# A change to a kernel

A Trainium2 kernel in raw Bass. Each change is traced through the code before it is run; then its result is given, and at the end why.

## The inputs

From the reference program:

~~~python
D_MODEL = 1024
BATCH = 1
SEQ = 128
DEPTH = 2
DEC_BATCH = 1
DEC_SEQ = 256
PAST_LEN = 128
GRID_W = 64
FN_WIDTH = D_MODEL // 4
FN_GROUPS = 4
FN_GROUP_DIM = FN_WIDTH // FN_GROUPS
DA_WIDTH = D_MODEL // 2
DA_HEADS = 4
DA_VDIM = DA_WIDTH // DA_HEADS
DA_HALF = DA_VDIM // 2
HG_WIDTH = D_MODEL // 4
HG_HEADS = 4
HG_DK = HG_WIDTH // HG_HEADS
HG_DV = HG_WIDTH // HG_HEADS
MIX_WIDTH = FN_WIDTH + DA_WIDTH + HG_WIDTH
PROJ_WIDTH = FN_WIDTH + 3 * DA_WIDTH + 5 * HG_WIDTH
CHUNK = 64
Q_BLOCK = 128
ROPE_THETA = 10000.0
N_EXPERTS = 64
TOP_K = 8
N_GROUPS = 8
TOPK_GROUPS = 4
D_EXPERT = 128
D_SHARED = 128
ROUTED_SCALE = 2.5
EPS = 1e-6
kernel_name = "hybrid_fnet_diffattn_hgrn2_moe_dit_step"
_drawn_inputs = setup_inputs
def setup_inputs(seed: int = 0) -> dict:
    key = jax.random.key(seed)
    ks = jax.random.split(key, 26)
    def nrm(k, shape, s):
        return jax.random.normal(k, shape, jnp.float32) * s
    return {
        'x_prompt': nrm(ks[0], (BATCH, SEQ, D_MODEL), 1.0),
        'x_sample': nrm(ks[1], (DEC_BATCH, DEC_SEQ, D_MODEL), 1.0),
        'cache_k': nrm(ks[2], (DEC_BATCH, DEPTH, PAST_LEN, DA_HEADS, 2 * DA_HALF), 1.0),
        'cache_v': nrm(ks[3], (DEC_BATCH, DEPTH, PAST_LEN, DA_HEADS, DA_VDIM), 1.0),
        'state_hgrn': nrm(ks[4], (DEC_BATCH, DEPTH, 2, HG_HEADS, HG_DK, HG_DV), 0.5),
        'c': nrm(ks[5], (DEC_BATCH, D_MODEL), 1.0),
        'c_ctx': nrm(ks[6], (D_MODEL,), 1.0),
        'w_ada': nrm(ks[7], (DEPTH, D_MODEL, 6 * D_MODEL), 0.5 * D_MODEL ** -0.5),
        'b_ada': nrm(ks[8], (DEPTH, 6 * D_MODEL), 0.02),
        'norm_g': 1.0 + nrm(ks[9], (DEPTH, 2, D_MODEL), 0.02),
        'w_in': nrm(ks[10], (DEPTH, D_MODEL, PROJ_WIDTH), D_MODEL ** -0.5),
        'w_fourier': nrm(ks[11], (DEPTH, FN_WIDTH, FN_WIDTH), FN_WIDTH ** -0.5),
        'lambdas': nrm(ks[12], (DEPTH, 4, DA_HALF), 0.1),
        'attn_norm_g': 1.0 + nrm(ks[13], (DEPTH, DA_VDIM), 0.02),
        'lower_bounds': nrm(ks[14], (DEPTH, 2, HG_WIDTH), 1.0),
        'hg_norm_g': 1.0 + nrm(ks[15], (DEPTH, HG_DV), 0.02),
        'w_out': nrm(ks[16], (DEPTH, MIX_WIDTH, D_MODEL), MIX_WIDTH ** -0.5),
        'w_router': nrm(ks[17], (DEPTH, D_MODEL, N_EXPERTS), D_MODEL ** -0.5),
        'router_bias': nrm(ks[18], (DEPTH, N_EXPERTS), 0.01),
        'w_gate': nrm(ks[19], (DEPTH, N_EXPERTS, D_MODEL, D_EXPERT), D_MODEL ** -0.5),
        'w_up': nrm(ks[20], (DEPTH, N_EXPERTS, D_MODEL, D_EXPERT), D_MODEL ** -0.5),
        'w_down': nrm(ks[21], (DEPTH, N_EXPERTS, D_EXPERT, D_MODEL), D_EXPERT ** -0.5),
        'ws_gate': nrm(ks[22], (DEPTH, D_MODEL, D_SHARED), D_MODEL ** -0.5),
        'ws_up': nrm(ks[23], (DEPTH, D_MODEL, D_SHARED), D_MODEL ** -0.5),
        'ws_down': nrm(ks[24], (DEPTH, D_SHARED, D_MODEL), D_SHARED ** -0.5),
        'final_g': 1.0 + nrm(ks[25], (D_MODEL,), 0.02),
    }
def setup_inputs(seed=0):
    import zlib
    import numpy as np
    out = dict(_drawn_inputs(seed))
    spreads = {}
    factors = {'state_hgrn': 5.483, 'hg_norm_g': 2.892, 'final_g': 2.779}
    for name, (base, spread) in spreads.items():
        noise = np.random.default_rng([zlib.crc32(name.encode()), seed]).standard_normal(out[name].shape)
        drawn = base * np.exp(spread * noise) if base else spread * noise
        out[name] = jnp.asarray(drawn.astype(out[name].dtype))
    for name, factor in factors.items():
        out[name] = (out[name] * factor).astype(out[name].dtype)
    return out
~~~

## The kernel

This version passes the check below. Parts that the changes do not touch are left out, as marked.

~~~python
from contextlib import ExitStack
import concourse.bass as bass
from concourse import mybir
F32 = mybir.dt.float32
F32R = mybir.dt.float32r
U8 = mybir.dt.uint8
I32 = mybir.dt.int32
U32 = mybir.dt.uint32
ALU = mybir.AluOpType
ACT = mybir.ActivationFunctionType
AX = mybir.AxisListType
P = 128
# ... lines 13 to 18 left out
HALVES = (64, 32, 16, 8)
# ... lines 20 to 31 left out
XSLOT = 7
# ... lines 33 to 37 left out
    out, at = {}, 0
# ... lines 39 to 43 left out
    def __init__(self, sem, start=0, layer=1):
        self.sem, self.start, self.layer = sem, start, layer
    def at(self, l, n):
        return self.start + l * self.layer + n
class InOrder:
    def __init__(self, eng, sem, start, layer, depth):
        self.eng, self.sem, self.start, self.layer, self.depth = eng, sem, start, layer, depth
# ... lines 51 to 59 left out
    def after(self, ins):
        self.n += 1
        ins.then_inc(self.sem, 1)
        self.eng.wait_ge(self.sem, self.base + self.n)
class Banks:
    def __init__(self, banks, full, empty, depth):
        self.banks, self.full_sem, self.empty_sem, self.depth = banks, full, empty, depth
        self.count = {"start": [0] * 8, "layer": [0] * 8, "final": [0] * 8}
        self.uses = {"start": {}, "layer": {}, "final": {}}
        self.turn = 0
    def plan(self, phase, stage, n, bank=None, each=1):
        for i in range(n):
            b = bank[i] if bank is not None else self.turn % 8
            if bank is None:
                self.turn += 1
            self.uses[phase][stage, i] = (b, self.count[phase][b])
            self.count[phase][b] += each
    def plan_one(self, phase, stage, i, bank):
        self.uses[phase][stage, i] = (bank, self.count[phase][bank])
        self.count[phase][bank] += 1
# ... lines 80 to 90 left out
    def claim(self, pe, stage, i=0, more=0):
        b, v = self._at(stage, i, more)
        pe.wait_ge(self.empty_sem[b], v + 1)
        return self.banks[b]
    def filled(self, ins, stage, i=0):
        ins.then_inc(self.full_sem[self.uses[self.phase][stage, i][0]], 1)
    def read(self, eng, stage, i=0, more=0):
        b, v = self._at(stage, i, more + 1)
        eng.wait_ge(self.full_sem[b], v)
        return self.banks[b]
    def emptied(self, ins, stage, i=0):
        ins.then_inc(self.empty_sem[self.uses[self.phase][stage, i][0]], 1)
    def wait_emptied(self, eng, stage, i=0, more=0):
        b, v = self._at(stage, i, more + 1)
        eng.wait_ge(self.empty_sem[b], v + 1)
def trunk_program(nc, T, CF, CM, y_prompt, y_sample, new_k, new_v, new_state):
    DEPTH, _, _, DH, VD = T["cache_k"].shape[1], 0, 0, T["cache_k"].shape[3], T["cache_k"].shape[4]
    D = T["x_prompt"].shape[2]
    NJ = D // P
    NTILE = (T["x_prompt"].shape[1] + T["x_sample"].shape[1]) // P
    TOK = NTILE * P
    SPAN = (slice(0, P), slice(P, TOK))
    DK = VD // 2
    HH, HK = T["state_hgrn"].shape[3], T["state_hgrn"].shape[4]
    HW = HH * HK
    DA = DH * VD
# ... lines 117 to 127 left out
    with ctx:
# ... lines 129 to 155 left out
        h_hi_slot = nc.alloc_sbuf_tensor_at("h_hi_slot", [P, 3 * D], F32, offset=h_hi_at)
# ... lines 157 to 163 left out
        aT = sb("aT", [P, 2, NTILE, 4 * P])
# ... lines 165 to 171 left out
        xT = sb("xT", [P, 2, NJ, P])
        w_lo = [overlay("w_lo0", [P, UNIT], aT_at), overlay("w_lo1", [P, UNIT], xT_at)]
        assert UNIT <= 6 * TOK
        def part(a, b, inner=TOK):
            return work[:, a * TOK:b * TOK].rearrange("p (c t) -> p c t", t=inner)
        hflat = h[:, :, :].rearrange("p j t -> p (j t)")
# ... lines 178 to 181 left out
        masks = sb("masks", [P, len(HALVES) + 2, P], U8)
# ... lines 183 to 194 left out
        hg_g = sb("hg_g", [P, HK])
        lambdas = sb("lambdas", [P, 4, DK])
        lam_init = sb("lam_init", [P, 2])
# ... lines 198 to 200 left out
        cache_k = mixer(DA)
        cache_v = mixer(DA)
        state0 = sb("state0", [P, 4, HK])
        final_g = hflat[:, 0:D]
# ... lines 205 to 209 left out
        qT = mixer(DH, TOK)
        kT = mixer(DH, KEYS)
        val = mixer(NTILE, DA)
        k_rows = mixer(DA)
        rot_t = mixer(2, 256)
        lam_p = sb("lam_p", [P, 2, DK])
        lam_s = sb("lam_s", [P, 2])
        neg_lam = sb("neg_lam", [P, 1])
        top = sb("top", [P, 2, 2])
# ... lines 219 to 234 stand in the diff
        gate_o = mixer(NTILE, HW)
        kk = part(6, 10, 2 * HW)
        kkT = hflat[:, 0:4 * TOK].rearrange("p (g t) -> p g t", g=4)
        cum = hflat[:, 4 * TOK:8 * TOK].rearrange("p (g t) -> p g t", g=4)
        qdec = big[:, 2 * TOK:6 * TOK].rearrange("p (g t) -> p g t", g=4)
        kdec = logf[:, :, :].rearrange("p i f -> p (i f)")[:, 0:4 * HW].rearrange("p (g f) -> p g f", g=4)
        diff = part(0, 4)
        inverse = part(2, 4)
        key_side = work[:, 4 * TOK:8 * TOK].rearrange("p (a c t) -> p a c t", a=2, c=2)
        query_side = work[:, 8 * TOK:12 * TOK].rearrange("p (a c t) -> p a c t", a=2, c=2)
        st_out = sb("st_out", [P, 4, HK])
        st_mid = sb("st_mid", [P, 4, HK])
        ho_sq = big[:, 6 * TOK:8 * TOK].rearrange("p (i f) -> p i f", i=NTILE)
        ho_r = sb("ho_r", [P, 2, NTILE * HH])
        edge = sb("edge", [P, 4])
        tick = sb("tick", [P, 1])
        at = [0]
        def scratch(*shape):
# ... lines 253 to 257 left out
            assert at[0] <= 8 * TOK
# ... lines 259 to 277 left out
        of_unit = xT[:, :, :, :].rearrange("p a j s -> p (a j s)")[:, 0:NTILE * TOP_K * NUNITS].rearrange("p (k u) -> p k u", u=NUNITS)
# ... lines 279 to 284 left out
        sil_shared, act_shared = part(8, 9)[:, 0, :], part(9, 10)[:, 0, :]
# ... lines 286 to 297 left out
        sums_dram = nc.dram_tensor("sums_scratch", (TOK * TOP_K, D), F32, kind="Internal").ap()
        banks = Banks([ctx.enter_context(nc.psum_tensor(f"bank{b}", [P, 512], F32)) for b in range(8)],
                      [sem(f"bank{b}_full") for b in range(8)], [sem(f"bank{b}_empty") for b in range(8)], DEPTH)
        CUTS = len(HALVES)
        NLEV = CUTS + 2
        banks.plan("start", "xT", 2 * NTILE)
        banks.turn = 0
# ... lines 305 to 332 stand in the diff
        for stage, n in (("out", NJ), ("ms2", 1), ("ada5", 2), ("router", 1),
                         ("hr", 2 * NTILE), ("modT5", 2)):
            banks.plan("layer", stage, n)
        banks.plan("layer", "sh", 2, [7, 0])
        banks.plan("layer", "places", 1, [6])
        banks.plan("layer", "ranks", 1, [7])
        banks.plan("layer", "ysh", 2 * NTILE, [0, 1, 2, 3, 4, 5])
        banks.plan("layer", "owner", 1, [7])
        banks.plan("layer", "table", 1, [6])
        for stage, b in (("XTa", 0), ("XTb", 1), ("GU", 2), ("AT", 3), ("Ya", 4), ("Yb", 5)):
            banks.plan("layer", stage, 1, [b], each=NUNITS)
        banks.plan("layer", "yT", 2 * NTILE, [6, 7, 0, 1, 2, 3])
        banks.plan("final", "rows", 2 * NTILE)
# ... lines 346 to 373 left out
        rope_done = Signal(sem("rope_done"))
# ... lines 375 to 378 left out
        lam_exp = Signal(sem("lam_exp"))
        ecum_ready = Signal(sem("ecum_ready"))
        qdec_ready = Signal(sem("qdec_ready"))
        kdec_ready = Signal(sem("kdec_ready"))
        diff_ready = Signal(sem("diff_ready"), 0, NLEV)
        fac_ready = Signal(sem("fac_ready"), 0, NLEV)
        pairs_summed = Signal(sem("pairs_summed"))
        pair_ready = Signal(sem("pair_ready"), 0, NLEV)
# ... lines 387 to 389 left out
        ntop_ready = Signal(sem("ntop_ready"), 0, NU)
        wts_ready = Signal(sem("wts_ready"), 0, NU)
# ... lines 392 to 459 left out
        def load_slot(i):
            s, turn = i % XSLOT, i // XSLOT
# ... lines 462 to 512 left out
        def _(sp):
# ... lines 514 to 521 left out
            for l in range(DEPTH):
                banks.enter("layer", l)
                for b, (_, parts) in enumerate(fixed):
                    slot_released(sp, l, b)
                    for j, n, at, src in parts:
                        dst = ring[:, b % NSLOT, at:at + j * n].rearrange("p (j n) -> p j n", j=j)
                        sp.dma_start(dst, src(l)).then_inc(slot_full[b % NSLOT], 16)
                def load_owner(i, w):
                    dst, full, _ = load_slot(i)
                    sources = (w_gate_all, w_up_all, w_down_all)
                    if w < E:
                        e = sp.value_load(owner_i[0:1, w:w + 1], min_val=0, max_val=E - 1)
                        for k, src in enumerate(sources):
                            sp.dma_start(dst[:, k * D:(k + 1) * D], src[bass.ds(e + l * E, 1)].rearrange("o p n -> (o p) n")).then_inc(full, 16)
# ... lines 536 to 561 left out
        def _(pool):
# ... lines 563 to 571 left out
            for l in range(DEPTH):
# ... lines 573 to 586 left out
                ):
                    pool.dma_start(dst, src).then_inc(params_in, 16)
# ... lines 589 to 595 left out
                banks.wait_emptied(pool, "st", 0)
# ... lines 597 to 599 left out
                for i, src in enumerate((T["ws_gate"][l].rearrange("(p j) f -> p (j f)", j=NJ),
                                         T["ws_up"][l].rearrange("(p j) f -> p (j f)", j=NJ), T["ws_down"][l])):
                    pool.dma_start(w_shared[:, i * D:(i + 1) * D], src).then_inc(shared_in, 16)
# ... lines 603 to 627 left out
        def _(pe):
            mm = nc.tensor.matmul
# ... lines 630 to 647 left out
            for l in range(DEPTH):
# ... lines 649 to 671 left out
                def modulation_turned(m):
                    for c in range(2):
                        banks.wait_emptied(pe, f"ada{m}", c)
                    for half in range(2):
                        bk = banks.claim(pe, f"modT{m}", half)
                        for j in range(4):
                            last = tr(bk[:, j * P:(j + 1) * P], mod_rows[:, m % 2, 4 * half + j:D:NJ], ident)
                        banks.filled(last, f"modT{m}", half)
# ... lines 680 to 706 left out
                def token_major(stage, n, units):
                    per = NJ // len(units)
                    for k, u in enumerate(units):
                        w = [part[:, :].rearrange("p (j n) -> p j n", j=per) for part in unit_in(u)]
                        for t in range(NTILE):
# ... lines 712 to 714 left out
                            cols = slice(t * P, (t + 1) * P)
# ... lines 716 to 744 left out
                for stage, src in (("rotq", qT), ("rotk", kT)):
                    for i in range(2):
                        bk = banks.claim(pe, stage, i)
                        for a in range(2):
                            banks.wait_emptied(pe, "q" if src is qT else "k", 2 * i + a)
# ... lines 750 to 761 left out
                for c in range(2):
                    bk = banks.claim(pe, "zT", c)
                    for k, name in enumerate(("c_chan", "s_chan")):
                        banks.wait_emptied(pe, "four1", 2 * c + k)
                        last = mm(bk[:, 0:TOK], const(name), four1[:, 2 * c + k, :], start=(k == 0), stop=(k == 1))
                    banks.filled(last, "zT", c)
                for c in range(2):
                    bk = banks.claim(pe, "fnT", c)
                    for k in range(2):
                        banks.wait_emptied(pe, "zT", k)
                        last = mm(bk[:, 0:TOK], w_four[:, k, c * P:(c + 1) * P], zT[:, k, :], start=(k == 0), stop=(k == 1))
                    banks.filled(last, "fnT", c)
                pe.wait_ge(kk_ready.sem, kk_ready.at(l, 1))
                for g in range(4):
                    bk = banks.claim(pe, "kkT", g)
                    for t in range(NTILE):
                        last = tr(bk[:, t * P:(t + 1) * P], kk[:, t, g * P:(g + 1) * P], ident)
                    banks.filled(last, "kkT", g)
                pe.wait_ge(logf_ready.sem, logf_ready.at(l, 1))
                for g in range(4):
                    bk = banks.claim(pe, "cum", g)
                    for t in range(NTILE):
                        last = mm(bk[:, t * P:(t + 1) * P], logf[:, t, g * P:(g + 1) * P], const("tri_f" if g < 2 else "tri_b"),
                                  start=True, stop=True)
                    banks.filled(last, "cum", g)
                for i, tiles in enumerate(((0, 0), (1, 2))):
                    bk = banks.claim(pe, "past", i)
                    for d, t in enumerate(tiles):
                        last = mm(bk[:, d * HW:(d + 1) * HW], const("past_f" if d == 0 else "past_b"),
# ... lines 791 to 825 stand in the diff
                            v = hv[:, t, hd * HK:(hd + 1) * HK]
                            last = mm(out, aT[:, 0, t, hd * P:(hd + 1) * P], v, start=True, stop=(t == 0))
                            if t > 0:
                                for d in range(2):
# ... lines 830 to 839 stand in the diff
                        for m in range(2):
                            bk = banks.claim(pe, "sc", 2 * u + m)
                            r = slice(m * DK, (m + 1) * DK)
                            last = mm(bk[:, 0:keys.stop - keys.start], qT[r, hd, t * P:(t + 1) * P], kT[r, hd, keys],
                                      start=True, stop=True)
                            banks.filled(last, "sc", 2 * u + m)
                    if 2 <= u < NU + 2:
                        v = u - 2
                        bk = banks.claim(pe, "wT", v)
                        pe.wait_ge(wts_ready.sem, wts_ready.at(l, v + 1))
                        for i in range(1 if UNITS[v][0] == 0 else 3):
                            last = tr(bk[:, i * P:(i + 1) * P], wts[:, v % 2, i * P:(i + 1) * P], ident)
                        banks.filled(last, "wT", v)
                    if u >= 3:
# ... lines 854 to 860 stand in the diff
                            last = mm(obk[:, hd * P:(hd + 1) * P], wT[:, v % 2, i * P:(i + 1) * P], src[:, hd * VD:(hd + 1) * VD],
# ... lines 862 to 867 stand in the diff
                    pe.wait_ge(anorm_ready.sem, anorm_ready.at(l, 1))
                    for hd in range(DH):
                        last = tr(bk[:, hd * P:(hd + 1) * P], att[:, t, hd * P:(hd + 1) * P], ident)
                    banks.filled(last, "oT", t)
                pe.wait_ge(hnorm_ready.sem, hnorm_ready.at(l, 1))
                for c in range(2):
                    bk = banks.claim(pe, "hgT", c)
                    for t in range(NTILE):
                        last = tr(bk[:, t * P:(t + 1) * P], gate_o[:, t, c * P:(c + 1) * P], ident)
                    banks.filled(last, "hgT", c)
                modulation_turned(4)
                for c in range(2):
                    banks.wait_emptied(pe, "fnT", c)
# ... lines 881 to 883 left out
                def square_summed(j):
                    if j == 0:
                        banks.claim(pe, "ms2")
                    pe.wait_ge(squared.sem, squared.at(l, 2 + j))
                    bk = banks.banks[banks.uses["layer"]["ms2", 0][0]]
                    ins = mm(bk[:, 0:TOK], ones[:, :], squares[:, j, :], start=(j == 0), stop=(j == NJ - 1))
                    if j == NJ - 1:
                        banks.filled(ins, "ms2")
# ... lines 892 to 972 left out
                def up(n):
                    for half in range(2):
                        _, full, level = expert_slot(n, half)
                        pe.wait_ge(full, level(l))
# ... lines 977 to 1026 left out
        def _(act_e):
# ... lines 1028 to 1035 left out
            def squares_of_x(state):
                act_e.wait_ge(x_ready.sem, state)
                af(squares, x[:, :, :], ACT.Square).then_inc(squared.sem, 1)
# ... lines 1039 to 1041 left out
            def rows_of_modulation(m):
                if m >= 2:
                    banks.read(act_e, f"modT{m - 2}", 1)
                for c in range(2):
                    bk = banks.read(act_e, f"ada{m}", c)
                    banks.emptied(af(mod_rows[:, m % 2, c * 512:(c + 1) * 512], bk[:, :], ACT.Copy), f"ada{m}", c)
            for l in range(DEPTH):
                order.enter("layer", l)
                banks.enter("layer", l)
                def split(units):
                    for u in units:
# ... lines 1053 to 1055 left out
                        af(w_hi[u % 2][:, :], unit_src(u), ACT.Copy).then_inc(w_hi_ready.sem, 1)
                def h_high(nth):
                    for j in range(NJ):
                        act_e.wait_ge(h_ready.sem, h_ready.at(l, (nth - 1) * NJ + j + 1))
                        af(h_hi[:, j, :], h[:, j, :], ACT.Copy).then_inc(h_hi_ready.sem, 1)
# ... lines 1061 to 1097 left out
                banks.emptied(af(k_rows[:, :], bk[:, :], ACT.Copy), "k_rows")
                bk = banks.read(act_e, "ckT")
                banks.emptied(af(kT[:, :, TOK:KEYS], bk[:, :].rearrange("p (a t) -> p a t", a=DH), ACT.Copy), "ckT")
                act_e.wait_ge(fgate_ready.sem, fgate_ready.at(l, 1))
                af(logf[:, :, :], logf[:, :, :], ACT.Ln).then_inc(logf_ready.sem, 1)
                for i in range(4):
                    bk = banks.read(act_e, "four1", i)
                    banks.emptied(af(four1[:, i, :], bk[:, 0:TOK], ACT.Copy), "four1", i)
                for c in range(2):
                    bk = banks.read(act_e, "zT", c)
                    banks.emptied(af(zT[:, c, :], bk[:, 0:TOK], ACT.Copy), "zT", c)
                for c in range(2):
                    bk = banks.read(act_e, "fnT", c)
                    banks.emptied(af(mixT[:, c, :], bk[:, 0:TOK], ACT.Copy), "fnT", c)
                for g in range(4):
                    bk = banks.read(act_e, "kkT", g)
                    banks.emptied(af(kkT[:, g, :], bk[:, 0:TOK], ACT.Copy), "kkT", g)
                for g in range(4):
                    bk = banks.read(act_e, "cum", g)
                    banks.emptied(af(cum[:, g, :], bk[:, 0:TOK], ACT.Copy), "cum", g)
                banks.read(act_e, "past", 1)
                for i in range(2):
                    bk = banks.read(act_e, "past", i)
                    banks.emptied(af(kdec[:, 2 * i:2 * i + 2, :], bk[:, :], ACT.Exp), "past", i)
                for g in range(4):
                    banks.wait_emptied(act_e, "cum", g)
# ... lines 1124 to 1132 stand in the diff
                        for d in range(2):
                            dv = flat(diff[:, 2 * d:2 * d + 2, :]).rearrange("p (b w) -> p b w", w=2 * w)
                            early, late = (-1.0, 1.0) if d == 0 else (1.0, -1.0)
                            af(dv[:, :, 0:w], dv[:, :, 0:w], ACT.Exp, scale=early)
                            last = af(dv[:, :, w:2 * w], dv[:, :, w:2 * w], ACT.Exp, scale=late)
                    else:
# ... lines 1139 to 1151 stand in the diff
                        for m in range(2):
                            bk = banks.read(act_e, "sc", 2 * u + m)
                            ins = af(prob[:, u % 2, m, 0:nk], bk[:, 0:nk], ACT.Exp, bias=ntop[:, u % 2, m:m + 1],
                                     scale=SCALE, accum_out=den[:, u % 2, m:m + 1])
                            banks.emptied(ins, "sc", 2 * u + m)
                    if 2 <= u < NU + 2:
                        v = u - 2
                        nk = P if UNITS[v][0] == 0 else 3 * P
                        bk = banks.read(act_e, "wT", v)
                        banks.emptied(af(wT[:, v % 2, 0:nk], bk[:, 0:nk], ACT.Copy), "wT", v)
                    if u >= 3 and UNITS[u - 3][1] == DH - 1:
# ... lines 1163 to 1169 stand in the diff
                rows_of_modulation(4)
                for t in range(NTILE):
                    bk = banks.read(act_e, "oT", t)
                    banks.emptied(af(mixT[:, 2:6, t * P:(t + 1) * P], bk[:, :].rearrange("p (a t) -> p a t", a=DH), ACT.Copy), "oT", t)
                for c in range(2):
                    bk = banks.read(act_e, "hgT", c)
                    banks.emptied(af(mixT[:, 6 + c, :], bk[:, 0:TOK], ACT.Copy), "hgT", c)
                for j in range(NJ):
                    banks.wait_emptied(act_e, "out", j)
                    af(squares[:, j, :], x[:, j, :], ACT.Square).then_inc(squared.sem, 1)
                root_of_mean("ms2")
                rows_of_modulation(5)
                bk = banks.read(act_e, "router")
                banks.emptied(af(score[:, :, :].rearrange("p i e -> p (i e)"), bk[:, 0:NTILE * E], ACT.Sigmoid), "router")
                for i in range(2 * NTILE):
                    bk = banks.read(act_e, "hr", i)
                    banks.emptied(af(x_rows[:, i // 2, (i % 2) * 512:(i % 2 + 1) * 512], bk[:, :], ACT.Copy), "hr", i)
                bk = banks.read(act_e, "sh", 0)
                banks.emptied(af(sil_shared, bk[:, 0:TOK], ACT.Silu), "sh", 0)
                for i in range(0, 2 * NTILE):
# ... lines 1190 to 1192 left out
                    banks.emptied(af(y_sum[:, i // 2, (i % 2) * 512:(i % 2 + 1) * 512], bk[:, :], ACT.Copy), "ysh", i)
                def rows_turned(n):
                    bk = banks.read(act_e, "XTa", 0, n)
                    banks.emptied(af(xT[:, n % 2, 0:4, :].rearrange("p j s -> p (j s)"), bk[:, :], ACT.Copy), "XTa")
# ... lines 1197 to 1226 left out
        def _(dve):
            tt, ts, stt = nc.vector.tensor_tensor, nc.vector.tensor_scalar, nc.vector.scalar_tensor_tensor
            copy, red = nc.vector.tensor_copy, nc.vector.tensor_reduce
# ... lines 1230 to 1240 left out
            copy(scond_wide[:, :, 0:2], scond[:, :, :]).then_inc(scond_spread, 1)
            after(tt(kk[:, 0, :], lb_all[:, 0, :], lb_all[:, 1, :], ALU.max))
            tt(kk[:, 1:3, :], lb_all[:, :, :], kk[:, 0, :].unsqueeze(1).broadcast_to([P, 2, 2 * HW]), ALU.subtract).then_inc(lb_diff, 1)
# ... lines 1244 to 1255 left out
            def modulation(m):
                for half in range(2):
                    bk = banks.read(dve, f"modT{m}", half)
                    parts = bk[:, :].rearrange("p (j g s) -> p j s g", j=4, g=4)[:, :, 0:2, :]
                    banks.emptied(red(mod[:, m, 4 * half:4 * half + 4, :], parts, AX.X, ALU.add), f"modT{m}", half)
                for half in range(2):
                    banks.wait_emptied(dve, f"modT{m}", half)
                after(tt(mod[:, m, :, :], mod[:, m, :, :], b_ada[:, m, :].unsqueeze(2).broadcast_to([P, NJ, 2]), ALU.add))
# ... lines 1264 to 1286 left out
            for l in range(DEPTH):
# ... lines 1288 to 1304 left out
                red(lam_s[:, :], lam_p[:, :, :], AX.X, ALU.add).then_inc(lam_sum.sem, 1)
# ... lines 1306 to 1321 left out
                after(tt(logf[:, :, :], logf[:, :, :], over_tiles(lb[:, :]), ALU.add))
                ts(logf[:, :, :], logf[:, :, :], LOG_DECAY_FLOOR, None, ALU.max).then_inc(fgate_ready.sem, 1)
                tt(kk[:, :, :], kk[:, :, :], over_tiles(om[:, :]), ALU.mult).then_inc(kk_ready.sem, 1)
                over_heads = lambda ap: ap.unsqueeze(1).broadcast_to([P, 2, TOK - P])
                for stage, dst in (("rotq", qT), ("rotk", kT)):
                    for i in range(2):
                        heads = dst[:, 2 * i:2 * i + 2, P:TOK]
                        bk = banks.read(dve, stage, i)
                        banks.emptied(tt(rot_t[:, :, :], bk[:, :].rearrange("p (a t) -> p a t", a=2), over_heads(const("sin")), ALU.mult), stage, i)
                        after(tt(heads, heads, over_heads(const("cos")), ALU.mult))
                        banks.wait_emptied(dve, stage, i)
                        last = tt(heads, heads, rot_t[:, :, :], ALU.add)
                        if stage == "rotk" and i == 1:
                            last.then_inc(rope_done.sem, 1)
                        else:
                            after(last)
                for i, tiles in enumerate(((0, 0), (1, 2))):
                    banks.wait_emptied(dve, "past", i)
                    for d, t in enumerate(tiles):
                        last = tt(kdec[:, 2 * i + d, :], kdec[:, 2 * i + d, :], kk[:, t, d * HW:(d + 1) * HW], ALU.mult)
                last.then_inc(kdec_ready.sem, 1)
                dve.wait_ge(ecum_ready.sem, ecum_ready.at(l, 1))
                copy(edge[:, 0:2], qdec[:, 0:2, 2 * P - 1])
                after(copy(edge[:, 2:4], qdec[:, 2:4, 2 * P]))
                qd = qdec[:, :, :].rearrange("p (d c) t -> p d (c t)", d=2)
                tt(qd, qd, hqT[:, :, :].rearrange("p c t -> p (c t)").unsqueeze(1).broadcast_to([P, 2, 2 * TOK]), ALU.mult)\
                    .then_inc(qdec_ready.sem, 1)
# ... lines 1349 to 1363 stand in the diff
                    nb = 2 * TOK // (2 * w)
                    for k, d in enumerate(range(2) if n < CUTS else (n - CUTS,)):
                        cd = blocks(cum[:, 2 * d:2 * d + 2, :])
# ... lines 1367 to 1374 stand in the diff
                        w = HALVES[n]
                        half = lambda ap, k, w=w: flat(ap).rearrange("p (b w) -> p b w", w=2 * w)[:, :, k * w:(k + 1) * w]
                        for k in range(2):
                            tt(half(ks, k), half(kkT[:, 2 * k:2 * k + 2, :], k), half(diff[:, 2 * k:2 * k + 2, :], k), ALU.mult)
                            o = 1 - k
                            last = tt(half(qs, k), half(hqT[:, :, :], k), half(diff[:, 2 * o:2 * o + 2, :], k), ALU.mult)
                    else:
                        d = n - CUTS
                        tt(flat(qs), flat(hqT[:, :, :]), flat(diff[:, 0:2, :]), ALU.mult)
                        last = tt(flat(ks), flat(kkT[:, 2 * d:2 * d + 2, :]), flat(inverse), ALU.mult)
                    last.then_inc(pair_ready.sem, 1)
                    if n + 1 < NLEV:
                        dve.wait_ge(pair_ready.sem, pair_ready.at(l, n + 1))
                        less_middle(n + 1)
                    if n == 0:
# ... lines 1390 to 1412 stand in the diff
                            bk = banks.read(dve, "sc", 2 * u + m)
# ... lines 1414 to 1420 stand in the diff
                            banks.wait_emptied(dve, "sc", 2 * v + m)
                        after(nc.vector.reciprocal(rden[:, v % 2, :], den[:, v % 2, :]))
                        after(tt(rden[:, v % 2, 1:2], rden[:, v % 2, 1:2], neg_lam[:, :], ALU.mult))
                        if v >= 2:
                            banks.read(dve, "wT", v - 2)
# ... lines 1426 to 1438 stand in the diff
                after(nc.vector.reciprocal(ho_r[:, 0, :], ho_r[:, 1, :]))
                after(tt(heads_a(att[:, :, :]), heads_a(att[:, :, :]), att_r[:, 0, :].unsqueeze(2).broadcast_to([P, NTILE * DH, VD]), ALU.mult))
                tt(heads_a(att[:, :, :]), heads_a(att[:, :, :]), attn_g[:, :].unsqueeze(1).broadcast_to([P, NTILE * DH, VD]), ALU.mult)\
                    .then_inc(anorm_ready.sem, 1)
                after(tt(heads_h(ho[:, :, :]), heads_h(ho[:, :, :]), ho_r[:, 0, :].unsqueeze(2).broadcast_to([P, NTILE * HH, HK]), ALU.mult))
                after(tt(heads_h(ho[:, :, :]), heads_h(ho[:, :, :]), hg_g[:, :].unsqueeze(1).broadcast_to([P, NTILE * HH, HK]), ALU.mult))
                tt(gate_o[:, :, :], gate_o[:, :, :], ho[:, :, :], ALU.mult).then_inc(hnorm_ready.sem, 1)
                modulation(4)
# ... lines 1447 to 1452 left out
                after(tt(biased[:, :, :], score[:, :, :], r_bias[:, :].unsqueeze(1).broadcast_to([P, NTILE, E]), ALU.add))
# ... lines 1454 to 1459 left out
                other = gs.unsqueeze(2).broadcast_to([P, NTILE, NG, NG])
                own = gs.unsqueeze(3).broadcast_to([P, NTILE, NG, NG])
# ... lines 1462 to 1464 left out
                after(tt(cmp_b[:, :, :], cmp_b[:, :, :], const("tie").unsqueeze(1).broadcast_to([P, NTILE, NG * NG]), ALU.mult))
# ... lines 1466 to 1596 left out
                def mixed_in(t):
                    s, cols = (0 if t == 0 else 1), slice(t * P, (t + 1) * P)
# ... lines 1599 to 1628 left out
def shape_constants(depth):
# ... lines 1630 to 1650 left out
    row, col = (t // 64)[None, :] * inv[:, None], (t % 64)[None, :] * inv[:, None]
# ... lines 1652 to 1661 left out
    masks = [f | b for f, b in zip(fwd[:-1], bwd[:-1])] + [fwd[-1], bwd[-1]]
# ... lines 1663 to 1665 left out
def kernel(**inputs):
# ... lines 1667 to 1671 left out
    depth, past, heads, kd = arrays["cache_k"].shape[1:]
    arrays["const_f"], arrays["const_m"], arrays["lam_init"] = shape_constants(depth)
    T = {name: nc.dram_tensor("in_" + name, a.shape, mybir.dt.from_np(a.dtype), kind="ExternalInput").ap()
# ... lines 1675 to 1683 left out
~~~

## The check

Each version is built for the chip and then run in the instruction-level simulator with its race detector on. The run must end, and the outputs must be finite and agree with the reference within bounds. A version can fail by a data race, a semaphore race, a deadlock, NaN or inf, wrong values, a read of memory that it has not written, or a refusal by the build. The simulator fills memory that was never written with NaN and refuses most reads of bytes that still belong to an earlier tile. The race detector takes semaphore waits and drains, with what follows from them, as order. Queue order serves between TensorE's matmuls and transposes, except in the row-tile case below; on another engine it does not order a compute instruction's write after an earlier compute instruction's read, whatever the distance. It also counts as data races, when nothing orders them, two engines on one PSUM bank and 32-partition quadrant, reads included; two matmuls from different row tiles of one tiling mode into one bank and quadrant; and two Pool instructions in which different Q7 cores both read or both write the same 16 partitions, the cores being counted from each operand's start partition. A wait on an engine's compute instruction covers its earlier compute instructions. Most reads of SBUF or PSUM bytes last written under another tensor's name are refused, padding included.

## Change 1, to the kernel above

~~~diff
--- before.py
+++ after.py
@@ -219,16 +219,17 @@
         ntop = sb("ntop", [P, 2, 2])
         den = sb("den", [P, 2, 2])
         rden = sb("rden", [P, 2, 2])
-        prob = hflat[:, 0:4 * TOK].rearrange("p (a m t) -> p a m t", a=2, m=2)
-        wts = hflat[:, 4 * TOK:6 * TOK].rearrange("p (a t) -> p a t", a=2)
-        wT = hflat[:, 6 * TOK:8 * TOK].rearrange("p (a t) -> p a t", a=2)
+        prob = h_hi_slot[:, 0:4 * TOK].rearrange("p (a m t) -> p a m t", a=2, m=2)
+        wts = h_hi_slot[:, 4 * TOK:6 * TOK].rearrange("p (a t) -> p a t", a=2)
+        wT = h_hi_slot[:, 6 * TOK:8 * TOK].rearrange("p (a t) -> p a t", a=2)
         logf = mixer(NTILE, 2 * HW)
-        att = logf
+        x_flat = xT[:, :, :, :].rearrange("p a j s -> p (a j s)")
+        att = x_flat[:, 0:NTILE * DA].rearrange("p (i f) -> p i f", i=NTILE)
+        att_sq = x_flat[:, NTILE * DA:NTILE * DA + DA]
         att_r = sb("att_r", [P, 2, NTILE * DH])
         u_fn = mixer(NTILE, FN)
         ho = u_fn
         four1 = part(0, 4)
-        att_sq = part(0, 4, DA)
         zT = part(4, 6)
         hqT = mixer(2, TOK)
         hv = mixer(NTILE, HW)
@@ -305,28 +306,32 @@
         for stage, n in (("ada0", 2), ("ms1", 1), ("modT0", 2), ("ada1", 2), ("modT1", 2),
                          ("ada2", 2), ("q", DH), ("k", DH), ("modT2", 2), ("v", NTILE), ("fn", NTILE), ("hq", 2),
                          ("hif", NTILE), ("hbg", NTILE), ("k_rows", 1), ("ckT", 1), ("rotq", 2), ("rotk", 2),
-                         ("four1", 4), ("zT", 2), ("fnT", 2), ("kkT", 4), ("cum", 4), ("past", 2), ("ada3", 2)):
+                         ("four1", 4), ("zT", 2), ("fnT", 2), ("kkT", 4), ("cum", 4), ("past", 2)):
             banks.plan("layer", stage, n)
-        for use in range(2 * NTILE * NLEV):
-            if use == 2 * NTILE:
-                banks.plan("layer", "modT3", 2)
-            banks.plan_one("layer", "lev", use, banks.turn % 8)
-            banks.turn += 1
-        for stage, n in (("st", 2), ("ho", 2)):
-            banks.plan("layer", stage, n)
+        banks.plan("layer", "ada3", 2, [0, 1])
+        banks.plan("layer", "modT3", 2, [2, 3])
+        banks.plan("layer", "lev", 4 * NLEV, [4, 5, 6, 7] * NLEV)
+        banks.plan("layer", "st", 2, [4, 5])
+        banks.plan("layer", "ho", 2, [6, 7])
         UNITS = [(t, hd) for t in range(NTILE) for hd in range(DH)]
         NU = len(UNITS)
-        ring6 = 0
+        ring3 = 0
         for u in range(NU + 3):
             if u < NU:
                 for m in range(2):
-                    banks.plan_one("layer", "sc", 2 * u + m, ring6 % 6)
-                    ring6 += 1
+                    banks.plan_one("layer", "sc", 2 * u + m, ring3 % 3)
+                    ring3 += 1
             if 2 <= u < NU + 2:
-                banks.plan_one("layer", "wT", u - 2, ring6 % 6)
-                ring6 += 1
+                banks.plan_one("layer", "wT", u - 2, ring3 % 3)
+                ring3 += 1
             if u >= 3 and UNITS[u - 3][1] == 0:
-                banks.plan_one("layer", "o", UNITS[u - 3][0], 6 + UNITS[u - 3][0] % 2)
+                banks.plan_one("layer", "o", UNITS[u - 3][0], 3)
+        LEVEL_PARTS = [((0, 1), 0), ((0, 1), 1), ((2,), 0), ((2,), 1)]
+        STEPS = [("level", 0), ("level", 1), ("unit", 0), ("unit", 1), ("level", 2), ("unit", 2), ("unit", 3), ("level", 3),
+                 ("unit", 4), ("unit", 5), ("level", 4), ("unit", 6), ("unit", 7), ("level", 5), ("unit", 8), ("unit", 9),
+                 ("states", 0), ("unit", 10), ("heads", 0), ("unit", 11), ("heads", 1), ("unit", 12), ("heads", 2),
+                 ("unit", 13), ("unit", 14)]
+        assert sorted(k for what, k in STEPS if what == "unit") == list(range(NU + 3))
         banks.turn = 0
         for stage, n in (("ada4", 2), ("oT", NTILE), ("hgT", 2), ("modT4", 2)):
             banks.plan("layer", stage, n)
@@ -791,35 +796,36 @@
                                   logf[:, t, d * HW:(d + 1) * HW], start=True, stop=True)
                     banks.filled(last, "past", i)
                 modulation_product(3)
-                for n in range(NLEV):
-                    if n == 1:
-                        modulation_turned(3)
+                def level(n):
                     ka, qa = key_side[:, n % 2, :, :], query_side[:, n % 2, :, :]
                     pe.wait_ge(pair_ready.sem, pair_ready.at(l, n + 1))
-                    for t in range(NTILE):
-                        for odd in range(2):
-                            use = (n * NTILE + t) * 2 + odd
-                            bk = banks.claim(pe, "lev", use)
-                            r = slice(HK * odd, HK * (odd + 1))
+                    for k, (tiles, odd) in enumerate(LEVEL_PARTS):
+                        bk = banks.claim(pe, "lev", 4 * n + k)
+                        r = slice(HK * odd, HK * (odd + 1))
+                        for i, t in enumerate(tiles):
                             for c in range(2):
-                                last = mm(bk[:, c * P:(c + 1) * P], ka[r, c, t * P:(t + 1) * P],
+                                last = mm(bk[:, (2 * i + c) * P:(2 * i + c + 1) * P], ka[r, c, t * P:(t + 1) * P],
                                           qa[r, c, t * P:(t + 1) * P], start=True, stop=True)
-                            banks.filled(last, "lev", use)
-                pe.wait_ge(kdec_ready.sem, kdec_ready.at(l, 1))
-                for i, tiles in enumerate(((0, 0), (1, 2))):
-                    bk = banks.claim(pe, "st", i)
-                    for d, t in enumerate(tiles):
-                        for a in range(2):
-                            last = mm(bk[:, (2 * d + a) * P:(2 * d + a + 1) * P], kdec[:, 2 * i + d, a * P:(a + 1) * P],
-                                      hv[:, t, a * P:(a + 1) * P], start=True, stop=True)
-                    banks.filled(last, "st", i)
-                pe.wait_ge(qdec_ready.sem, qdec_ready.at(l, 1))
-                pe.wait_ge(pairs_summed.sem, pairs_summed.at(l, 1))
-                banks.wait_emptied(pe, "st", 1)
-                for odd in range(2):
-                    bk = banks.claim(pe, "ho", odd)
-                    r = slice(HK * odd, HK * (odd + 1))
-                    for t in range(NTILE):
+                        banks.filled(last, "lev", 4 * n + k)
+                def states():
+                    pe.wait_ge(kdec_ready.sem, kdec_ready.at(l, 1))
+                    for i, tiles in enumerate(((0, 0), (1, 2))):
+                        bk = banks.claim(pe, "st", i)
+                        for d, t in enumerate(tiles):
+                            for a in range(2):
+                                last = mm(bk[:, (2 * d + a) * P:(2 * d + a + 1) * P], kdec[:, 2 * i + d, a * P:(a + 1) * P],
+                                          hv[:, t, a * P:(a + 1) * P], start=True, stop=True)
+                        banks.filled(last, "st", i)
+                def heads(t):
+                    if t == 0:
+                        pe.wait_ge(qdec_ready.sem, qdec_ready.at(l, 1))
+                        pe.wait_ge(pairs_summed.sem, pairs_summed.at(l, 1))
+                        banks.wait_emptied(pe, "st", 1)
+                    for odd in range(2):
+                        if t == 0:
+                            banks.claim(pe, "ho", odd)
+                        bk = banks.banks[banks.uses["layer"]["ho", odd][0]]
+                        r = slice(HK * odd, HK * (odd + 1))
                         for c in range(2):
                             hd = 2 * c + odd
                             out = bk[:, (2 * t + c) * HK:(2 * t + c + 1) * HK]
@@ -830,10 +836,12 @@
                                     src = state0 if (t == 1) == (d == 0) else st_mid
                                     last = mm(out, qdec[r, 2 * d + c, t * P:(t + 1) * P], src[r, 2 * d + c, :],
                                               start=False, stop=(d == 1))
-                    banks.filled(last, "ho", odd)
-                pe.wait_ge(rope_done.sem, rope_done.at(l, 1))
-                banks.wait_emptied(pe, "ckT")
-                for u in range(NU + 3):
+                        if t == NTILE - 1:
+                            banks.filled(last, "ho", odd)
+                def unit(u):
+                    if u == 0:
+                        pe.wait_ge(rope_done.sem, rope_done.at(l, 1))
+                        banks.wait_emptied(pe, "ckT")
                     if u < NU:
                         t, hd = UNITS[u]
                         keys = slice(0, P) if t == 0 else slice(P, KEYS)
@@ -854,7 +862,8 @@
                         v = u - 3
                         t, hd = UNITS[v]
                         if hd == 0:
-                            obk = banks.claim(pe, "o", t)
+                            banks.claim(pe, "o", t)
+                        obk = banks.banks[banks.uses["layer"]["o", t][0]]
                         banks.wait_emptied(pe, "wT", v)
                         srcs = [val[:, 0, :]] if t == 0 else [val[:, 1, :], val[:, 2, :], cache_v[:, :]]
                         for i, src in enumerate(srcs):
@@ -862,6 +871,17 @@
                                       start=(i == 0), stop=(i == len(srcs) - 1))
                         if hd == DH - 1:
                             banks.filled(last, "o", t)
+                for what, k in STEPS:
+                    if what == "level":
+                        level(k)
+                        if k == 0:
+                            modulation_turned(3)
+                    elif what == "unit":
+                        unit(k)
+                    elif what == "states":
+                        states()
+                    else:
+                        heads(k)
                 modulation_product(4)
                 for t in range(NTILE):
                     bk = banks.claim(pe, "oT", t)
@@ -1124,9 +1144,7 @@
                 af(qdec[:, :, :], cum[:, :, :], ACT.Exp).then_inc(ecum_ready.sem, 1)
                 act_e.wait_ge(lam_sum.sem, lam_sum.at(l, 1))
                 af(lam_s[:, :], lam_s[:, :], ACT.Exp).then_inc(lam_exp.sem, 1)
-                for n in range(NLEV):
-                    if n == 2:
-                        rows_of_modulation(3)
+                def level(n):
                     act_e.wait_ge(diff_ready.sem, diff_ready.at(l, n + 1))
                     if n < CUTS:
                         w = HALVES[n]
@@ -1139,13 +1157,14 @@
                         after(af(inverse, diff[:, 0:2, :], ACT.Exp, scale=-1.0))
                         last = af(diff[:, 0:2, :], diff[:, 0:2, :], ACT.Exp)
                     last.then_inc(fac_ready.sem, 1)
-                for odd in range(2):
-                    bk = banks.read(act_e, "ho", odd)
-                    src = bk[:, 0:6 * HK].rearrange("p (i a d) -> p i a d", i=NTILE, a=2)
-                    of_heads = lambda ap: ap.rearrange("p i (a b d) -> p i a b d", a=2, b=2)[:, :, :, odd, :]
-                    af(of_heads(ho[:, :, :]), src, ACT.Copy)
-                    banks.emptied(af(of_heads(ho_sq), src, ACT.Square), "ho", odd)
-                for u in range(NU + 3):
+                def heads_taken():
+                    for odd in range(2):
+                        bk = banks.read(act_e, "ho", odd)
+                        src = bk[:, 0:6 * HK].rearrange("p (i a d) -> p i a d", i=NTILE, a=2)
+                        of_heads = lambda ap: ap.rearrange("p i (a b d) -> p i a b d", a=2, b=2)[:, :, :, odd, :]
+                        af(of_heads(ho[:, :, :]), src, ACT.Copy)
+                        banks.emptied(af(of_heads(ho_sq), src, ACT.Square), "ho", odd)
+                def unit(u):
                     if u < NU:
                         nk = P if UNITS[u][0] == 0 else KEYS - P
                         act_e.wait_ge(ntop_ready.sem, ntop_ready.at(l, u + 1))
@@ -1163,7 +1182,19 @@
                         t = UNITS[u - 3][0]
                         bk = banks.read(act_e, "o", t)
                         af(att[:, t, :], bk[:, :], ACT.Copy)
-                        banks.emptied(af(att_sq[:, t, :], bk[:, :], ACT.Square), "o", t)
+                        for hd in range(DH):
+                            cols = slice(hd * P, (hd + 1) * P)
+                            last = af(att_sq[:, cols], bk[:, cols], ACT.Square, accum_out=att_r[:, 0, t * DH + hd:t * DH + hd + 1])
+                        banks.emptied(last, "o", t)
+                for what, k in STEPS:
+                    if what == "level":
+                        level(k)
+                        if k == 0:
+                            rows_of_modulation(3)
+                    elif what == "unit":
+                        unit(k)
+                    elif what == "heads" and k == NTILE - 1:
+                        heads_taken()
                 act_e.wait_ge(sums_ready.sem, sums_ready.at(l, 1))
                 af(att_r[:, 1, :], att_r[:, 0, :], ACT.Sqrt, bias=eps_t[:, :], scale=1.0 / VD)
                 af(ho_r[:, 1, :], ho_r[:, 0, :], ACT.Sqrt, bias=eps_t[:, :], scale=1.0 / HK).then_inc(roots_ready.sem, 1)
@@ -1349,15 +1380,14 @@
                 def masked(n):
                     d = 1 if n == NLEV - 1 else 0
                     if n > 0:
-                        banks.wait_emptied(dve, "lev", 2 * NTILE * n - 1)
-                    for t in range(NTILE):
-                        for odd in range(2):
-                            use = (n * NTILE + t) * 2 + odd
-                            bk = banks.read(dve, "lev", use)
+                        banks.wait_emptied(dve, "lev", 4 * n - 1)
+                    for k, (tiles, odd) in enumerate(LEVEL_PARTS):
+                        bk = banks.read(dve, "lev", 4 * n + k)
+                        for i, t in enumerate(tiles):
                             ins = nc.vector.copy_predicated(aT[:, d, t, :].rearrange("p (a b t) -> p a b t", a=2, b=2)[:, :, odd, :],
                                                             masks[:, n, :].unsqueeze(1).broadcast_to([P, 2, P]),
-                                                            bk[:, 0:2 * P].rearrange("p (a t) -> p a t", a=2))
-                            banks.emptied(ins, "lev", use)
+                                                            bk[:, 2 * i * P:(2 * i + 2) * P].rearrange("p (a t) -> p a t", a=2))
+                        banks.emptied(ins, "lev", 4 * n + k)
                 def less_middle(n):
                     w = HALVES[n] if n < CUTS else BASE // 2
                     blocks = lambda ap: flat(ap).rearrange("p (b w) -> p b w", w=2 * w)
@@ -1367,8 +1397,7 @@
                         at = w - 1 if d == 0 else w
                         last = tt(blocks(diff[:, 2 * k:2 * k + 2, :]), cd, cd[:, :, at:at + 1].broadcast_to([P, nb, 2 * w]), ALU.subtract)
                     last.then_inc(diff_ready.sem, 1)
-                less_middle(0)
-                for n in range(NLEV):
+                def level(n):
                     dve.wait_ge(fac_ready.sem, fac_ready.at(l, n + 1))
                     ks, qs = key_side[:, n % 2, :, :], query_side[:, n % 2, :, :]
                     if n < CUTS:
@@ -1390,23 +1419,20 @@
                         dve.wait_ge(aT_zero.sem, aT_zero.at(l, 1))
                     else:
                         masked(n - 1)
-                    if n == 1:
-                        modulation(3)
-                masked(NLEV - 1)
-                banks.wait_emptied(dve, "lev", 2 * NTILE * NLEV - 1)
-                tt(aT[:, 0, :, :], aT[:, 0, :, :], aT[:, 1, :, :], ALU.add).then_inc(pairs_summed.sem, 1)
-                bk = banks.read(dve, "st", 0)
-                sv = bk[:, :].rearrange("p (g n) -> p g n", g=4)
-                copy(st_out[0:HK, :, :], sv[0:HK, :, 0:HK])
-                banks.emptied(copy(st_out[HK:P, :, :], sv[HK:P, :, HK:P]), "st", 0)
-                after(tt(st_mid[:, :, :], state0[:, :, :], edge[:, :].unsqueeze(2).broadcast_to([P, 4, HK]), ALU.mult))
-                bk = banks.read(dve, "st", 1)
-                sv = bk[:, :].rearrange("p (g n) -> p g n", g=4)
-                tt(st_mid[0:HK, :, :], st_mid[0:HK, :, :], sv[0:HK, :, 0:HK], ALU.add)
-                banks.emptied(tt(st_mid[HK:P, :, :], st_mid[HK:P, :, :], sv[HK:P, :, HK:P], ALU.add), "st", 1)
-                dve.wait_ge(lam_exp.sem, lam_exp.at(l, 1))
-                after(stt(neg_lam[:, :], lam_s[:, 1:2], lam_s[:, 0:1], lam_init[:, 0:1], ALU.subtract, ALU.subtract))
-                for u in range(NU + 1):
+                def states():
+                    masked(NLEV - 1)
+                    banks.wait_emptied(dve, "lev", 4 * NLEV - 1)
+                    tt(aT[:, 0, :, :], aT[:, 0, :, :], aT[:, 1, :, :], ALU.add).then_inc(pairs_summed.sem, 1)
+                    bk = banks.read(dve, "st", 0)
+                    sv = bk[:, :].rearrange("p (g n) -> p g n", g=4)
+                    copy(st_out[0:HK, :, :], sv[0:HK, :, 0:HK])
+                    banks.emptied(copy(st_out[HK:P, :, :], sv[HK:P, :, HK:P]), "st", 0)
+                    after(tt(st_mid[:, :, :], state0[:, :, :], edge[:, :].unsqueeze(2).broadcast_to([P, 4, HK]), ALU.mult))
+                    bk = banks.read(dve, "st", 1)
+                    sv = bk[:, :].rearrange("p (g n) -> p g n", g=4)
+                    tt(st_mid[0:HK, :, :], st_mid[0:HK, :, :], sv[0:HK, :, 0:HK], ALU.add)
+                    banks.emptied(tt(st_mid[HK:P, :, :], st_mid[HK:P, :, :], sv[HK:P, :, HK:P], ALU.add), "st", 1)
+                def unit(u):
                     if u < NU:
                         nk = P if UNITS[u][0] == 0 else KEYS - P
                         for m in range(2):
@@ -1414,7 +1440,7 @@
                             last = red(top[:, u % 2, m:m + 1], bk[:, 0:nk], AX.X, ALU.max)
                         after(last)
                         ts(ntop[:, u % 2, :], top[:, u % 2, :], -SCALE, None, ALU.mult).then_inc(ntop_ready.sem, 1)
-                    if u >= 1:
+                    if 1 <= u <= NU:
                         v = u - 1
                         nk = P if UNITS[v][0] == 0 else KEYS - P
                         for m in range(2):
@@ -1426,13 +1452,24 @@
                         after(ts(wts[:, v % 2, 0:nk], prob[:, v % 2, 0, 0:nk], rden[:, v % 2, 0:1], None, ALU.mult))
                         stt(wts[:, v % 2, 0:nk], prob[:, v % 2, 1, 0:nk], rden[:, v % 2, 1:2], wts[:, v % 2, 0:nk], ALU.mult, ALU.add)\
                             .then_inc(wts_ready.sem, 1)
+                dve.wait_ge(lam_exp.sem, lam_exp.at(l, 1))
+                after(stt(neg_lam[:, :], lam_s[:, 1:2], lam_s[:, 0:1], lam_init[:, 0:1], ALU.subtract, ALU.subtract))
+                less_middle(0)
+                for what, k in STEPS:
+                    if what == "level":
+                        level(k)
+                        if k == 1:
+                            modulation(3)
+                    elif what == "unit":
+                        unit(k)
+                    elif what == "states":
+                        states()
                 for t in range(NTILE):
                     banks.wait_emptied(dve, "o", t)
                 for odd in range(2):
                     banks.wait_emptied(dve, "ho", odd)
                 heads_a = lambda ap: ap.rearrange("p i (a d) -> p (i a) d", a=DH)
                 heads_h = lambda ap: ap.rearrange("p i (a d) -> p (i a) d", a=HH)
-                red(att_r[:, 0, :], heads_a(att_sq), AX.X, ALU.add)
                 red(ho_r[:, 0, :], heads_h(ho_sq[:, :, :]), AX.X, ALU.add).then_inc(sums_ready.sem, 1)
                 dve.wait_ge(roots_ready.sem, roots_ready.at(l, 1))
                 nc.vector.reciprocal(att_r[:, 0, :], att_r[:, 1, :])
~~~

### Trace

1. Hunks in order.
   - Buffers: `prob`, `wts`, `wT` move from `hflat` to `h_hi_slot`. `att` leaves `logf` for `x_flat` (a view of `xT`). `att_sq` leaves `work` for the tail of `xT` and shrinks to one tile.
   - Plan: `ada3` on banks 0,1; `modT3` on 2,3; `lev` 24 uses on 4-7; `st` 4,5; `ho` 6,7; `sc`/`wT` on a ring of 0-2; `o` on 3. New lists are `LEVEL_PARTS` and `STEPS`.
   - PE, ACT and DVE: the loops become `level`, `states`, `heads`, `unit`, called in `STEPS` order.
   - ACT: the squares of `o` use `accum_out` into `att_r`, and DVE's `red(att_r…)` goes.
   - DVE: `masked` takes two tiles from one bank, and `neg_lam` moves before `less_middle(0)`.

2. Sizes. TOK = 384, D = 1024, NJ = 8. `h_hi_slot` holds 3*D = 3072 floats per partition, and `wT` ends at 8*TOK = 3072, an exact fit. `xT` holds 2*8*128 = 2048; `att` takes 3*512 = 1536 and `att_sq` 512, also exact. Neither overruns, and no SBUF is added.

3. Who else owns `h_hi_slot`? `h_high` writes `h_hi` on ACT, and PE reads it in the projections. The first `prob` write is ACT `unit(0)`, behind `ntop_ready` at 1, which DVE raises after `banks.read(dve, "sc", …)`. PE issues that `sc` matmul after the projections, and a wait on it covers them. DVE's first `wts` write, in `unit(1)`, follows the same reads. Afterwards PE's reads of `wT` precede `o` filled, ACT reads `o`, and DVE waits for `o` emptied before anything later. Every read of `prob[…0:nk]`, `wts` and `wT` is of bytes written under `h_hi_slot` in the same unit. The slot is the size of one expert's three matrices; its loads in `load_owner` need `owner_i`, which a router result must supply. The lines that place `w_shared` and gate its load (597 to 599) are left out, so only the printed order is judged.

4. `att` shares bytes with `w_lo1`. PE's reads of `w_lo1` belong to `token_major` and its neighbours, all before `four1`. ACT first writes `att` in `unit(6)` after `o` 0 is filled, later on PE. The printed ACT code after the heads has no split for `out`. DVE and PE then read only the 1536 columns written under `xT`. `of_unit` and the expert rows come after the router. Since `kdec` is a view of `logf`, `att` had to leave it once units precede `states`; it has.

5. `att_sq` is rewritten for each tile. Is that ordered? The four writes of one tile are disjoint 128-column slices. Between tiles, `o` t+1 is claimed on bank 3 only after `banks.emptied(last, "o", t)`, and ACT reads it only once filled, so a semaphore chain stands between. Nobody reads `att_sq`.

6. `accum_out` writes `att_r[:, 0, t * DH + hd]`, indices 0 to 11, matching `heads_a`'s tile-head order. `den` already takes a sum this way without being zeroed. ACT's `Sqrt` reads those sums after `sums_ready`, which DVE raises after `wait_emptied(dve, "o", t)` for all three tiles; that increment sits on the fourth square and covers the earlier three. DVE's reciprocal into row 0 waits `roots_ready`, attached to a later ACT instruction than the read. The removed `red` took no count with it, because `sums_ready` sits on the `ho_r` one.

7. Per-bank order against the plan. Bank 0: `ada3`, then ring uses. Bank 2: `modT3` 0, then ring. Bank 3: `modT3` 1, then `o` 0,1,2. Banks 4,5: six `lev`, then `st`. Banks 6,7: six `lev`, then `ho`. PE runs `modulation_product(3)`, level 0, `modulation_turned(3)`, level 1, units, so each bank's claims come in planned order. `banks.turn = 0` before `ada4` makes the later stages independent of the removed turns.

8. The ring by hand. u=0: banks 0,1. u=1: banks 2,0. u=2: `sc4` 1, `sc5` 2, `wT0` 0. The pattern 1,2,0 holds to u=11 (ring 31 to 33). u=12: `wT10` on 34 % 3 = 1. u=13: `wT11` on 2. At u=3, `sc6` on bank 1 needs `sc4` emptied by ACT `unit(2)`, which needs `ntop_ready` 3 from DVE `unit(2)`, which needs only PE `unit(2)`. No claim waits on its own unit.

9. Does the interleaving close a cycle? First trip: DVE `neg_lam` needs `lam_exp`, which ACT raises after `ecum_ready` and `lam_sum`, both independent of `diff`. Then `less_middle(0)`, ACT level 0, DVE level 0, PE level 0. ACT empties `ada3` after its level 0, letting PE turn `modT3`. DVE level 1 raises `pair_ready` 2 before `masked(0)`, which empties banks 4-7 for PE level 1; `modulation(3)` then empties banks 2,3 for `sc2` and `o` 0.
   Middle: after units 0,1 DVE level 2 waits `fac_ready` 3, which ACT gives after its `unit(1)`, itself needing only `ntop_ready` 2. `diff_ready` 3 came from DVE level 1. At u=7 `o` 1 needs `o` 0 emptied by ACT `unit(6)`, already earlier.
   Last: PE `states` claims bank 4 after DVE `masked(5)`, at the head of DVE's `states`; DVE then reads `st`. `heads(0)` needs `pairs_summed`, `st` 1 emptied and `lev` 22, 23 emptied, all from that DVE step. ACT's `heads_taken` follows PE's `heads(2)`. DVE does nothing for u=13,14, as `1 <= u <= NU` says. No cycle appears.

10. `lev` layout. Bank 4 gets tiles 0 and 1 at columns `(2 * i + c) * P`, up to 512, one whole bank. DVE reads `2 * i * P:(2 * i + 2) * P` with a = c, the same slices. Each bank sees one `odd`, so different row tiles do not meet in one bank. Nothing accumulates there, so clearing the bits with each start is harmless.

11. `heads` now loops t outside `odd`. For each 64-column output, start, then two adds, follow one another before the next start in that bank. The Trainium skill's PSUM page says `first_mm` clears bits, not data, over the bank and the quadrants written, so finished groups keep their sums. The `o` groups are likewise finished within one `unit`.

12. Buffer reuse in the mixed loop. `key_side[n % 2]` is rewritten after `masked(n - 2)` has read all four `lev` banks of that level, so PE has finished. `wts[v % 2]` still waits on `wT` v-2 filled. ACT rewrites `prob[u % 2]` behind `ntop_ready` u+1, which covers DVE's `unit(u - 1)`. `kkT` and `cum` stay in `hflat`, now untouched by units. `diff` no longer shares bytes with `att_sq`.

13. Counts and names. The number of `after` calls per layer is unchanged on ACT and DVE (`neg_lam` moved, not added), so `InOrder` bases hold. `level` in `up(n)` and `last` inside the new functions are locals.

14. Weighing. No printed line yields a fault. The riskiest new access is `prob` in `h_hi_slot`, closed in front by `ntop_ready` after the `sc` read, and behind by `wait_emptied(dve, "o", t)`. What remains is the unseen placement of `w_shared`. The forecast is a pass.

Verdict before the run: it passes the check (chance of passing: 83 in 100).

### Result

The version passed the check.

## Why change 1 passed

A near version failed with a data race:

~~~text
PsumBankConflict: PSUM bank conflict (core 0): PE WRITE(bank5) and the earlier PE WRITE(bank5) both use PSUM bank 5, partitions 0-31, and nothing orders them: the earlier instruction is PE instruction #714 and engine PE is only synchronized with PE instructions through #696. PSUM collision: two Tensor Engine matmuls from different row tiles (stationary operands at SBUF partitions 0 and 64, tiling mode 64x128) write the same PSUM bank quadrant (partitions 0-127 and 0-127) without ordering. The PE array runs different row tiles of one tiling mode concurrently; on trn2 this is NRT error 1004 (PSUM_COLLISION) at 4 or more fp32 columns per matmul and silently wrong sums at 1-2 columns.
[cut]
~~~

From that version to this one (the hunks that bear on the fault; one other is left out):

~~~diff
--- before.py
+++ after.py
@@ -311,20 +311,21 @@
         banks.plan("layer", "ada3", 2, [0, 1])
         banks.plan("layer", "modT3", 2, [2, 3])
-        banks.plan("layer", "lev", NTILE * NLEV, [5, 6, 7] * NLEV)
-        banks.plan("layer", "st", 2, [5, 6])
-        banks.plan("layer", "ho", 2, [7, 5])
+        banks.plan("layer", "lev", 4 * NLEV, [4, 5, 6, 7] * NLEV)
+        banks.plan("layer", "st", 2, [4, 5])
+        banks.plan("layer", "ho", 2, [6, 7])
         UNITS = [(t, hd) for t in range(NTILE) for hd in range(DH)]
         NU = len(UNITS)
-        ring4 = 0
+        ring3 = 0
         for u in range(NU + 3):
             if u < NU:
                 for m in range(2):
-                    banks.plan_one("layer", "sc", 2 * u + m, ring4 % 4)
-                    ring4 += 1
+                    banks.plan_one("layer", "sc", 2 * u + m, ring3 % 3)
+                    ring3 += 1
             if 2 <= u < NU + 2:
-                banks.plan_one("layer", "wT", u - 2, ring4 % 4)
-                ring4 += 1
+                banks.plan_one("layer", "wT", u - 2, ring3 % 3)
+                ring3 += 1
             if u >= 3 and UNITS[u - 3][1] == 0:
-                banks.plan_one("layer", "o", UNITS[u - 3][0], 4)
+                banks.plan_one("layer", "o", UNITS[u - 3][0], 3)
+        LEVEL_PARTS = [((0, 1), 0), ((0, 1), 1), ((2,), 0), ((2,), 1)]
         STEPS = [("level", 0), ("level", 1), ("unit", 0), ("unit", 1), ("level", 2), ("unit", 2), ("unit", 3), ("level", 3),
                  ("unit", 4), ("unit", 5), ("level", 4), ("unit", 6), ("unit", 7), ("level", 5), ("unit", 8), ("unit", 9),
@@ -799,13 +800,12 @@
                     ka, qa = key_side[:, n % 2, :, :], query_side[:, n % 2, :, :]
                     pe.wait_ge(pair_ready.sem, pair_ready.at(l, n + 1))
-                    for t in range(NTILE):
-                        bk = banks.claim(pe, "lev", n * NTILE + t)
-                        for odd in range(2):
-                            r = slice(HK * odd, HK * (odd + 1))
+                    for k, (tiles, odd) in enumerate(LEVEL_PARTS):
+                        bk = banks.claim(pe, "lev", 4 * n + k)
+                        r = slice(HK * odd, HK * (odd + 1))
+                        for i, t in enumerate(tiles):
                             for c in range(2):
-                                hd = 2 * c + odd
-                                last = mm(bk[:, hd * P:(hd + 1) * P], ka[r, c, t * P:(t + 1) * P],
+                                last = mm(bk[:, (2 * i + c) * P:(2 * i + c + 1) * P], ka[r, c, t * P:(t + 1) * P],
                                           qa[r, c, t * P:(t + 1) * P], start=True, stop=True)
-                        banks.filled(last, "lev", n * NTILE + t)
+                        banks.filled(last, "lev", 4 * n + k)
                 def states():
                     pe.wait_ge(kdec_ready.sem, kdec_ready.at(l, 1))
@@ -1381,10 +1381,12 @@
                     d = 1 if n == NLEV - 1 else 0
                     if n > 0:
-                        banks.wait_emptied(dve, "lev", NTILE * n - 1)
-                    for t in range(NTILE):
-                        bk = banks.read(dve, "lev", n * NTILE + t)
-                        banks.emptied(nc.vector.copy_predicated(aT[:, d, t, :].rearrange("p (a t) -> p a t", a=DH),
-                                                                masks[:, n, :].unsqueeze(1).broadcast_to([P, DH, P]),
-                                                                bk[:, :].rearrange("p (a t) -> p a t", a=DH)), "lev", n * NTILE + t)
+                        banks.wait_emptied(dve, "lev", 4 * n - 1)
+                    for k, (tiles, odd) in enumerate(LEVEL_PARTS):
+                        bk = banks.read(dve, "lev", 4 * n + k)
+                        for i, t in enumerate(tiles):
+                            ins = nc.vector.copy_predicated(aT[:, d, t, :].rearrange("p (a b t) -> p a b t", a=2, b=2)[:, :, odd, :],
+                                                            masks[:, n, :].unsqueeze(1).broadcast_to([P, 2, P]),
+                                                            bk[:, 2 * i * P:(2 * i + 2) * P].rearrange("p (a t) -> p a t", a=2))
+                        banks.emptied(ins, "lev", 4 * n + k)
                 def less_middle(n):
                     w = HALVES[n] if n < CUTS else BASE // 2
~~~

The tightest spot is the repacked `lev` output. `ka[r, c, …]` with `r = slice(HK * odd, HK * (odd + 1))` starts at partition 0 or 64, so the two values of `odd` are different row tiles.

The rule comes from the PSUM page and from the message: two matmuls from different row tiles of one tiling mode must not write one bank and quadrant unordered. Disjoint columns and queue order do not help.

`LEVEL_PARTS = [((0, 1), 0), ((0, 1), 1), ((2,), 0), ((2,), 1)]` gives each bank use one `odd`. With `[4, 5, 6, 7] * NLEV`, banks 4 and 6 take `odd` 0 and banks 5 and 7 take `odd` 1. `ho` keeps one `odd` per bank too.

The near version claimed one bank per tile, then ran `for odd in range(2)` into it at `bk[:, hd * P:(hd + 1) * P]`. Its message names bank 5 and stationary operands at partitions 0 and 64 in mode 64x128. The pair is likely tile 0's matmuls for the two `odd` values: `lev` used banks 5 to 7, and `sc` only 0 to 3. The earlier kernel was protected by claiming a `lev` use for every (t, odd).

The other moves hold by `ntop_ready`, by the emptied waits on `o`, and by the unchanged `sums_ready` increment.

On a chip. No chip run of this version is shown, and a pass in the simulator leaves that open.

The trace in hindsight. Step 10 decided it: "Each bank sees one `odd`, so different row tiles do not meet in one bank" is the property the near version lacked. Step 14 ranked `prob` in `h_hi_slot` as riskier.

Step 11 is false in "For each 64-column output, start, then two adds". The adds stand under `if t > 0`: tile 0's two outputs per bank get one matmul and no add, and only the four outputs of tiles 1 and 2 get two adds. Its conclusion survives.

The ring (34 % 3 = 1, 35 % 3 = 2), the 24 `lev` uses and the sizes 3072 and 2048 recount correctly.

Step 3 on `w_shared` and step 4 on `w_lo1` rested partly on left-out lines; for these inputs the pass settles both under the checker.

To carry over. When matmul outputs are repacked into fewer PSUM banks, list each matmul's stationary start partition per bank use. Matmuls from different row tiles of one tiling mode that write one quadrant need separate banks, or a wait or an explicit drain between them, even when their columns are disjoint.
